# A change to a kernel

A Trainium2 kernel in raw Bass. Each change is traced through the code before it is run; then its result is given, and at the end why.

## The inputs

From the reference program:

~~~python
D_MODEL = 1024
BATCH = 1
SEQ = 512
DEPTH = 2
N_MIXERS = 2
SSM_GROUP = 16
SSM_GROUPS = D_MODEL // SSM_GROUP
SSM_STATE = 64
CONV_WIDTH = 3
FFN_HIDDEN = ((8 * D_MODEL + 3 * 256 - 1) // (3 * 256)) * 256
N_SSM_LAYERS = (DEPTH + 1) // 2
N_CONV_LAYERS = DEPTH // 2
RMS_EPS = 1e-6
DT_MIN = 1e-3
DT_MAX = 1e-1
N_ATTN_LAYERS = (DEPTH + 1) // 2
N_HGRN_LAYERS = DEPTH // 2
ATTN_HEAD_DIM = 64
ATTN_HEADS = D_MODEL // ATTN_HEAD_DIM
DILATED_PATTERNS = ((128, 1), (512, 4), (2048, 16))
N_GROUPS = len(DILATED_PATTERNS)
ROPE_THETA = 10000.0
HGRN_EXPAND = 128
HGRN_HEADS = D_MODEL // HGRN_EXPAND
HGRN_DK = HGRN_EXPAND
HGRN_DV = D_MODEL // HGRN_HEADS
HGRN_CHUNK = 64
D_FF = 4 * D_MODEL
LN_EPS = 1e-5
DEEPNORM_ALPHA = (2 * DEPTH) ** 0.25
DEEPNORM_BETA = (8 * DEPTH) ** -0.25
F32 = jnp.float32
_drawn_inputs = setup_inputs
def setup_inputs(seed=0):
    out = dict(first_inputs(seed))
    for name, value in second_inputs(seed + 1).items():
        if name != "x":
            out[name + "_2"] = value
    return out
def setup_inputs(seed=0):
    import zlib
    import numpy as np
    out = dict(_drawn_inputs(seed))
    spreads = {}
    factors = {'norm1_g': 4.498,
     'norm2_g': 6.319,
     'b_ada': 2.91,
     'ssm_a_re': 64.0,
     'ssm_a_im': 47.384,
     'ssm_log_step': 55.64,
     'ssm_b_re': 64.0,
     'ssm_b_im': 64.0,
     'ssm_c_re': 64.0,
     'ssm_c_im': 64.0,
     'final_g': 2.819,
     'hgrn_norm_g_2': 24.077,
     'lb_logits_2': 8.0}
    for name, (base, spread) in spreads.items():
        noise = np.random.default_rng([zlib.crc32(name.encode()), seed]).standard_normal(out[name].shape)
        drawn = base * np.exp(spread * noise) if base else spread * noise
        out[name] = __import__('jax').numpy.asarray(drawn.astype(out[name].dtype))
    for name, factor in factors.items():
        out[name] = (out[name] * factor).astype(out[name].dtype)
    return out
~~~

## The kernel

This version passes the check below. Parts that the changes do not touch are left out, as marked.

~~~python
import math
from contextlib import ExitStack
import numpy as np
from concourse import mybir
from concourse.alu_op_type import AluOpType as ALU
F32 = mybir.dt.float32
F32R = mybir.dt.float32r
BF16 = mybir.dt.bfloat16
I32 = mybir.dt.int32
ACT = mybir.ActivationFunctionType
AX = mybir.AxisListType
P = 128
D = 1024
T = 512
KT = D // P
# ... lines 16 to 25 left out
P_SSM = 0
P_FFN_A = P_SSM + 4
P_CONV = P_FFN_A + 17
P_CONVO = P_CONV + 8
P_FFN_B = P_CONVO + 2
P_ATTN = P_FFN_B + 17
P_ATTNO = P_ATTN + 24
P_FFN_C = P_ATTNO + 2
P_HGRN = P_FFN_C + 16
P_HGRNO = P_HGRN + 8
P_FFN_D = P_HGRNO + 2
N_PAIRS = P_FFN_D + 16
def half_width(p):
    if P_CONV <= p < P_CONVO:
        return (4 * 384, 4 * 384)
    if P_ATTN <= p < P_ATTNO:
        return {0: (2048, 2048), 1: (1024, 1024), 2: (1536, 1536)}[(p - P_ATTN) % 3]
    if P_HGRN <= p < P_HGRNO:
# ... lines 44 to 47 left out
def build(nc, xT, xU, cT, adaw, bada, norms, s5a, s5bc, s5d, wstream, convw, lnp, hgn, lbl,
          rot, masks, hmask, consts, jsel, gsel, out):
    with ExitStack() as ctx:
        masks = masks.bitcast(BF16)
        def sem(name):
            return ctx.enter_context(nc.semaphore(name))
        def sb(name, shape, dt=F32, c=ctx):
            return c.enter_context(nc.sbuf_tensor(name, shape, dt))
        X = sb("X", [P, KT, T])
        Gh = sb("Gh", [P, KT, T], F32R)
        Gl = sb("Gl", [P, KT, T], F32R)
        raw = sb("raw", [P, 2, HALF])
        cst = sb("cst", [P, 3 * P + 4])
        ident, ones_d, ones_h = cst[:, 0:P], cst[:, P:2 * P], cst[:, 2 * P:3 * P]
# ... lines 62 to 71 left out
        sq = sb("sq", [P, 2, T])
        Rn = sb("Rn", [P, T])
        PS = ctx.enter_context(nc.psum_tensor("PS", [P, 8, 512], F32))
# ... lines 75 to 100 left out
        Kf = sb("Kf", [P, 8, P], c=s5)
        u_s = sb("u_s", [P, 2, T], c=s5)
        U_s = sb("U_s", [P, 2, 8, NC_S5], c=s5)
        rt = sb("rt", [P, 4, 4 * NC_S5], c=s5)
        ZZ = sb("ZZ", [P, 2, 4 * NC_S5], c=s5)
        WW = sb("WW", [P, 2, 4 * NC_S5], c=s5)
        Xin = sb("Xin", [P, 2, 4, NC_S5 + 1], c=s5)
        Yi = sb("Yi", [64, 8, 8, 16], c=s5)
        yv = sb("yv", [P, T], c=s5)
        yg = sb("yg", [P, T], c=s5)
        s5.close()
        Hh = sb("Hh", [P, KT, T], F32R)
        Hl = sb("Hl", [P, KT, T], F32R)
        Wh = sb("Wh", [P, 2, 2 * HALF], F32R)
        Wl = sb("Wl", [P, 2, 2 * HALF], F32R)
# ... lines 116 to 121 stand in the diff
        MK1 = sb("MK1", [P, 256], BF16, c=at)
        QK = sb("QK", [P, 6, T], c=at)
        V = sb("V", [P, 4, 3 * P], c=at)
        swp = mu
        Pr = nv[:, :, :].rearrange("p a t -> p (a t)")[:, 0:768]
        PT = nv[:, :, :].rearrange("p a t -> p (a t)")[:, 768:1536]
        sm = sb("sm", [P, 2, 4], c=at)
        at.close()
        hg = ExitStack()
        HM = sb("HM", [P, 4, P], c=hg)
        RST = sb("RST", [P, T], c=hg)
        HQ, HKD, HKE, HS0, HS1 = (sb(n, [P, T], c=hg) for n in ("HQ", "HKD", "HKE", "HS0", "HS1"))
        Hq = (HQ, sq[:, 1, :])
        Hkd = (HKD, tmp[:, 1, :])
        Hke = (HKE, tmp[:, 2, :])
        Hf = (HS1, nv[:, 0, :])
        Hb = (HS0, tmp[:, 0, :])
        Heb = (tmp[:, 3, :], nv[:, 2, :])
        Hemb = (mu, nv[:, 1, :])
        HkT = (HS0, mu)
        Ham = (HS1, tmp[:, 0, :])
        Hv = (nv[:, 0, :], nv[:, 2, :])
        Hln = (nv[:, 1, :], HS0)
# ... lines 145 to 154 left out
        consts_in = sem("consts_in")
        x_in = sem("x_in")
        xu_in = sem("xu_in")
        late_in = sem("late_in")
        raw_in = [sem("raw_in0"), sem("raw_in1")]
        ada_used = sem("ada_used")
        ada2_in = [sem("ada2_in0"), sem("ada2_in1")]
        ada2_used, c2_in, c2_act = sem("ada2_used"), sem("c2_in"), sem("c2_act")
        split_h = sem("split_h")
        split_l = sem("split_l")
        acc_ready = sem("acc_ready")
        free_act = sem("free_act")
        free_dve = sem("free_dve")
        out_done = sem("out_done")
        v_ord = sem("v_ord")
# ... lines 170 to 175 stand in the diff
        nm_v = sem("nm_v")
        nm_r0 = sem("nm_r0")
        nm_t = sem("nm_t")
        nm_h = sem("nm_h")
        nm_l = sem("nm_l")
        class Order:
            def __init__(self, eng, s):
                self.eng, self.s, self.n = eng, s, 0
            def step(self, ins):
                ins.then_inc(self.s, 1)
                self.n += 1
            def sync(self):
                self.eng.wait_ge(self.s, self.n)
            def link(self, ins):
                self.step(ins)
                self.sync()
        s5_s = {n: sem("s5_" + n) for n in (
            "fir", "mods", "cact", "ab", "sel", "rn", "ru", "abu", "tab", "e", "f", "tr", "ftc", "kx", "kf", "inc",
            "xin", "inter", "yi", "y", "yv", "g", "gh", "gl", "u", "prm_a", "prm_v")}
        lb_diff, lb_done = sem("lb_diff"), sem("lb_done")
        hid_t = sem("hid_t")
        hid_f = sem("hid_f")
        hid_h = sem("hid_h")
        hid_l = sem("hid_l")
        at_s = {n: sem("at_" + n) for n in ("swap", "swf", "qk", "v", "s", "max", "p", "pn", "pt", "ptc", "o", "otl")}
        hg_s = {n: sem("hg_" + n) for n in (
# ... lines 202 to 204 left out
            "ln",
# ... lines 206 to 213 left out
            "kt",
# ... lines 215 to 219 left out
            "sq",
# ... lines 221 to 228 left out
        HID = {"A": 0, "CV": 22, "B": 30, "C": 52, "D": 84}
        @block.sync
        def _(sp):
# ... lines 232 to 235 left out
            sp.dma_start(X[:, :, :], xT).then_inc(x_in, 16)
# ... lines 237 to 261 left out
            load_run(P_CONV, P_CONVO)
            load_run(P_CONVO, P_FFN_B)
# ... lines 264 to 266 left out
            sp.wait_ge(nm_x, 8 * 4)
# ... lines 268 to 272 left out
                for q in range(3):
                    load(P_ATTN + 3 + 3 * i + q, half_width(P_ATTN + q))
            load_run(P_ATTNO, P_HGRN)
            load(P_HGRN, half_width(P_HGRN))
            load(P_HGRN + 1, half_width(P_HGRN + 1))
            sp.wait_ge(nm_x, 8 * 6)
            for dst, src in ((HM[:, :, :], hmask[:, 0:4 * P].rearrange("p (r k) -> p r k", r=4)), (RST[:, :], hmask[:, 4 * P:4 * P + T])):
                sp.dma_start(dst, src).then_inc(late_in, 16)
            with sp.Fori(0, 3) as i:
                for q in range(2):
                    load(P_HGRN + 2 + 2 * i + q, half_width(P_HGRN + q))
            load_run(P_HGRNO, N_PAIRS)
            sp.wait_ge(nm_l, 8 * 8)
            sp.dma_start(out, X[:, :, :]).then_inc(out_done, 16)
            sp.wait_ge(out_done, 16)
# ... lines 288 to 302 stand in the diff
            last.then_inc(s5_s["sel"], 1)
            pe.wait_ge(s5_s["rn"], 1)
            rr = Rn[0:1, :].rearrange("p (c j) -> p j c", j=CL)
            for j in range(CL):
                last = mm(PS[:, 2, 0:NC_S5], JS[:, j, :], rr[:, j, :], start=j == 0, stop=j == CL - 1)
            last.then_inc(s5_s["ru"], 1)
            pe.wait_ge(s5_s["abu"], 1)
            def s5_lags(t):
                b = t % 2
                pe.wait_ge(s5_s["f"], t + 1)
                if t:
                    pe.wait_ge(s5_s["ftc"], t)
                for c in range(2):
                    for i in range(4):
                        last = nc.tensor.transpose(PS[:, 1 + c, i * P:(i + 1) * P], Ft[:, b, c, i, :, :].rearrange("p j h -> p (j h)"), ident)
# ... lines 318 to 321 left out
                for e in range(2):
                    r = slice(64 * e, 64 * e + 64)
                    for c in range(2):
                        last = mm(PS[r, 3, :], Bb[r, b, c, :], Et[r, b, c, 0:8, :, :].rearrange("p l i h -> p (l i h)"),
                                  start=c == 0, stop=c == 1)
                last.then_inc(s5_s["kx"], 1)
            def s5_increments(t):
# ... lines 329 to 333 left out
                for i in range(4):
                    for e in range(2):
                        for c in range(2):
                            last = mm(PS[64 * e:64 * e + 64, 4, c * 256 + i * 64:c * 256 + i * 64 + 64],
# ... lines 338 to 341 left out
            for t in range(KT):
# ... lines 343 to 348 left out
                for l in range(CL):
                    last = mm(yp[:, :, l:CL], Kf[:, l, :], uv[:, :, 0:CL - l], start=l == 0, stop=False, skip_group_check=True)
# ... lines 351 to 356 left out
                for g in range(8):
                    e, i = g // 4, g % 4
                    r = slice(64 * e, 64 * e + 64)
                    for c in range(2):
                        last = mm(PS[0:64, 5 + g // 4, (g % 4) * P:(g % 4) * P + P], Xin[r, c, i, 0:NC_S5],
                                  Et[r, b, c, 1:9, i, :], start=c == 0, stop=c == 1)
                last.then_inc(s5_s["inter"], 1)
                if t + 1 < KT:
                    s5_increments(t + 1)
                pe.wait_ge(s5_s["yi"], t + 1)
                for j in range(CL):
                    last = mm(yp[:, :, j], Yi[:, j, :, :].rearrange("p g h -> p (g h)"), ident[0:64, 0:64], start=False, stop=j == CL - 1, skip_group_check=True)
                last.then_inc(s5_s["y"], 1)
            def wait_pair(p):
                pe.wait_ge(split_l, 2 * p + 2)
# ... lines 372 to 378 stand in the diff
                    if ready is not None and m == 0:
                        ready(k)
                    c0 = (k // 4) * HALF + (k % 4) * w + m * P
                    o = PS[:, 4 * s + m, :]
                    mm(o, Wh[:, s, c0:c0 + P], xl[:, k, :], start=k == 0, stop=False)
                    mm(o, Wl[:, s, c0:c0 + P], xh[:, k, :], start=False, stop=False)
                    last = mm(o, Wh[:, s, c0:c0 + P], xh[:, k, :], start=False, stop=k == kt - 1)
                    if k == kt - 1:
                        last.then_inc(acc_ready, 1 if m < nt - 1 else 5 - nt)
                if by_k:
                    for k in range(lead):
                        for m in range(nt):
                            one(k, m)
                    for m in range(nt):
                        for k in range(lead, kt):
                            one(k, m)
                else:
# ... lines 396 to 403 stand in the diff
                return lambda k: pe.wait_ge(hid_l, first + k + 1)
            def swiglu(p0, n, name):
                h0 = HID[name]
                p, done = p0, 0
                for ci, tiles in enumerate(DFF_CHUNKS0):
                    for j in range(tiles // 2):
                        first = ci == 0 and j == 0
                        product(p, p % 2, KT, 4, Hh, Hl, by_k=first, ready=after_norm(n) if first else None)
# ... lines 412 to 418 stand in the diff
                    done += tiles
            def sq_relu(p0, n, name, ln):
                h0 = HID[name]
                for ci in range(4):
                    for j in range(4):
                        p = p0 + 4 * ci + j
                        first = ci == 0 and j == 0
# ... lines 426 to 454 stand in the diff
            pe.wait_ge(late_in, 16 * 9)
            for un in range(8):
                p = P_ATTN + 3 * un
                product(p, p % 2, KT, 4, Hh, Hl, by_k=un == 0, ready=after_norm(4) if un == 0 else None)
                if un:
                    pe.wait_ge(at_s["otl"], 2 * un)
                product(p + 1, (p + 1) % 2, KT, 2, Hh, Hl)
                p2 = p + 2
                s = p2 % 2
                wait_pair(p2)
                for r in range(4):
                    for perm, n0, n1 in ((False, 0, P), (True, P, 3 * P)):
                        for k in range(KT):
                            c0 = (k // 4) * HALF + (k % 4) * 384
                            o = PS[:, 4 * s + r, n0:n1]
                            mm(o, tokens(Hl, k, r, perm), Wh[:, s, c0 + n0:c0 + n1], start=k == 0, stop=False)
                            mm(o, tokens(Hh, k, r, perm), Wl[:, s, c0 + n0:c0 + n1], start=False, stop=False)
                            last = mm(o, tokens(Hh, k, r, perm), Wh[:, s, c0 + n0:c0 + n1], start=False, stop=k == KT - 1)
                    last.then_inc(acc_ready, 1)
                sb0, tb0 = 4 * (1 - s), 4 * s
                pe.wait_ge(free_act, p2)
                pe.wait_ge(free_dve, p2)
                pe.wait_ge(at_s["qk"], 6 * (un + 1))
                def scores(g):
# ... lines 479 to 486 left out
                    mm(PS[:, b, :], identb[:, :], MK0[:, r, :], start=True, stop=False)
                    mm(PS[:, b, :], q[0], QK[rows, 1, :], start=False, stop=True)
                    mm(PS[:, b + 1, 0:256], identb[:, :], MK1[:, :], start=True, stop=False, skip_group_check=True)
                    mm(PS[:, b + 1, 0:P], q[1], k[1], start=False, stop=False, skip_group_check=True)
                    mm(PS[:, b + 1, P:2 * P], q[2], k[2], start=False, stop=True, skip_group_check=True).then_inc(at_s["s"], 1)
                scores(0)
                def outputs(g):
# ... lines 494 to 496 left out
                    for j in range(6):
                        v = V[:, j, 64 * h:64 * h + 64] if j < 4 else V[:, r, (j - 3) * P + 64 * h:(j - 3) * P + 64 * h + 64]
                        last = mm(PS[64 * h:64 * h + 64, tb0 + 2 + h, r * P:(r + 1) * P], v, PT[:, j * P:(j + 1) * P], start=j == 0, stop=j == 5)
                    last.then_inc(at_s["o"], 1)
                for g in range(8):
                    if g < 7:
                        scores(g + 1)
                    if g:
                        outputs(g - 1)
                    tot = 8 * un + g
                    pe.wait_ge(at_s["pn"], tot + 1)
                    if g == 0:
                        pe.wait_ge(at_s["v"], un + 1)
                    if g == 0 and un:
                        pe.wait_ge(at_s["ptc"], tot)
                    for j in range(6):
                        last = nc.tensor.transpose(PS[:, tb0 + j // 4, (j % 4) * P:(j % 4) * P + P], Pr[:, j * P:(j + 1) * P], ident)
# ... lines 514 to 520 stand in the diff
                p = P_HGRN + 2 * un
                product(p, 0, KT, 4, Hh, Hl, by_k=un == 0, ready=after_norm(6) if un == 0 else None, lead=6)
                wait_pair(p + 1)
                for r in range(4):
                    for k in range(KT):
                        c0 = (k // 4) * HALF + (k % 4) * 256
                        o = PS[:, 4 + r, 0:256]
                        tk = slice(r * P, (r + 1) * P)
                        mm(o, Hl[:, k, tk], Wh[:, 1, c0:c0 + 256], start=k == 0, stop=False)
                        mm(o, Hh[:, k, tk], Wl[:, 1, c0:c0 + 256], start=False, stop=False)
                        last = mm(o, Hh[:, k, tk], Wh[:, 1, c0:c0 + 256], start=False, stop=k == KT - 1)
                    last.then_inc(acc_ready, 1)
                for h in range(2):
                    g = 2 * un + h
                    if h == 0:
# ... lines 536 to 540 left out
                    last.then_inc(hg_s["kt"], 1)
                    for r in range(4):
                        last = mm(PS[:, 4 * h, r * P:(r + 1) * P], Hkd[h][:, r * P:(r + 1) * P], Hq[h][:, r * P:(r + 1) * P], start=True, stop=True)
                    last.then_inc(hg_s["a"], 1)
                for h in range(2):
# ... lines 546 to 549 left out
                    for c in range(7):
                        rows = slice(64 * (c % 2), 64 * (c % 2) + 64)
                        last = mm(PS[:, 4 * h + 2 + c % 2, (c // 2) * P:(c // 2) * P + P], kT[rows, c // 2, :], vh[rows, c // 2, :], start=True, stop=True)
                    last.then_inc(hg_s["kv"], 1)
                for h in range(2):
                    g = 2 * un + h
                    vh = HV[:, :, h * P:(h + 1) * P]
                    pe.wait_ge(hg_s["am"], g + 1)
                    pe.wait_ge(hg_s["st"], g + 1)
                    am = Ham[h][:, :].rearrange("p (r i) -> p r i", r=4)
                    for r in range(4):
                        mm(PS[:, 4 * h, r * P:(r + 1) * P], vh[:, r, :], am[:, r, :], start=True, stop=False, skip_group_check=True)
                        for c in (2 * r, 2 * r + 1):
                            if c:
                                last = mm(PS[:, 4 * h, c * 64:c * 64 + 64], SS[:, c - 1, :], Hq[h][:, c * 64:c * 64 + 64],
                                          start=False, stop=c % 2 == 1, skip_group_check=True)
                    last.then_inc(hg_s["o"], 1)
                    if h == 0:
                        pe.wait_ge(hg_s["sq"], g + 1)
                        mm(PS[:, 1, :], ones_h, sq[:, 0, :], start=True, stop=True).then_inc(hg_s["ms"], 1)
# ... lines 570 to 588 stand in the diff
                A(Rn[:, :], nv[:, 1, :], ACT.Exp, scale=-0.5).then_inc(nm_r0, 1)
            def split(p, widths):
                s = p % 2
                for h in range(2):
                    act.wait_ge(raw_in[h], 16 * (N_ADA // 2 + p + 1))
                    if h == 0 and p >= 2:
                        act.wait_ge(acc_ready, 4 * (p - 1))
                    nc.scalar.copy(Wh[:, s, h * HALF:h * HALF + widths[h]], raw[:, h, 0:widths[h]]).then_inc(split_h, 1)
            def ahead(p):
# ... lines 598 to 604 stand in the diff
                for k in range(KT):
                    act.wait_ge(nm_t, 8 * (n - 1) + k + 1)
                    if shift is None:
                        nc.scalar.copy(Hh[:, k, :], X[:, k, :]).then_inc(nm_h, 1)
                    else:
                        A(Hh[:, k, :], tmp[:, k % 4, :], ACT.Identity, bias=shift(k)).then_inc(nm_h, 1)
            act.wait_ge(consts_in, 160)
            A(c_act[:, :], c_act[:, :], ACT.Silu).then_inc(s5_s["cact"], 1)
            act.wait_ge(s5_s["prm_v"], 1)
            A(prm[:, 10, :], prm[:, 9, :], ACT.Sin).then_inc(s5_s["prm_a"], 1)
            A(prm[:, 11, :], prm[:, 9, :], ACT.Sin, scale=0.5).then_inc(s5_s["prm_a"], 1)
            act.wait_ge(x_in, 16)
            squares(0)
            act.wait_ge(nm_v, 1)
            o.link(A(yv[:, :], yg[:, :], ACT.Ln))
            A(u_s[:, 0, :], yv[:, :], ACT.Exp, scale=-0.5).then_inc(nm_r0, 1)
# ... lines 621 to 626 left out
            for t in range(KT):
                if t + 1 < KT:
                    s5_ft(t + 1)
                act.wait_ge(s5_s["inter"], t + 1)
                if t:
                    act.wait_ge(s5_s["y"], t)
                nc.scalar.copy(Yi[:, :, :, :].rearrange("p j g h -> p g j h"),
                               PS[0:64, 5:7, :].rearrange("p b (g j h) -> p (b g) j h", g=4, j=8)).then_inc(s5_s["yi"], 1)
                act.wait_ge(s5_s["yv"], t + 1)
                if t:
                    act.wait_ge(s5_s["gl"], t)
                o.link(A(yg[:, :], yv[:, :], ACT.Gelu_apprx_tanh))
                nc.scalar.copy(Gh[:, t, :], yg[:, :]).then_inc(s5_s["gh"], 1)
            act.wait_ge(s5_s["gl"], KT)
            act.wait_ge(s5_s["y"], KT)
            act.wait_ge(s5_s["mods"], 1)
            split(0, half_width(0))
# ... lines 644 to 649 stand in the diff
                    act.wait_ge(acc_ready, 4 * p + 3 + m)
                    A(tmp[:, m, :], PS[:, 4 * (p % 2) + 2 + m, :], ACT.Sigmoid).then_inc(hid_t, 1)
                act.wait_ge(hid_t, 2 * j + 2)
                act.sem_inc(free_act, 1)
            norm(1, lambda k: MODS[:, 24 + k:25 + k])
            hc = [8, 0]
            def act_free(n_hid_t):
                act.wait_ge(hid_t, n_hid_t)
                act.sem_inc(free_act, 1)
            def up_pair(p, func, g0, nt):
                ahead(p)
                for m in range(nt):
                    t = hc[1] + m
                    act.wait_ge(acc_ready, 4 * p + m + 1)
                    if t >= 4:
                        act.wait_ge(hid_l, t - 3)
                    A(tmp[:, t % 4, :], PS[:, 4 * (p % 2) + m, :], func).then_inc(hid_t, 1)
                hc[0] += nt
                act_free(hc[0])
                for m in range(nt):
                    t = hc[1] + m
                    act.wait_ge(hid_f, 8 + t + 1)
                    nc.scalar.copy(Gh[:, g0 + m, :], tmp[:, t % 4, :]).then_inc(hid_h, 1)
                hc[1] += nt
            def down_pair(p):
                ahead(p)
                act.sem_inc(free_act, 1)
            def swiglu(p0):
                p = p0
                for tiles in DFF_CHUNKS0:
                    for j in range(tiles // 2):
# ... lines 681 to 686 left out
            A(c_act2[:, :], c_act2[:, :], ACT.Silu).then_inc(c2_act, 1)
# ... lines 688 to 690 left out
            o.link(A(LB[:, 3, :], LB[:, 2, :], ACT.Sigmoid, scale=-1.0))
            A(LB[:, 2, :], LB[:, 2, :], ACT.Sigmoid).then_inc(lb_done, 1)
            for j in range(8):
# ... lines 694 to 698 left out
                A(tmp[:, 2, :], PS[:, 4 * (p % 2) + 1, :], ACT.Identity).then_inc(hid_t, 1)
# ... lines 700 to 702 left out
                nc.scalar.copy(Gh[:, j, :], tmp[:, 3, :]).then_inc(hid_h, 1)
                hc[1] += 1
            for j in range(2):
                down_pair(P_CONVO + j)
# ... lines 707 to 710 left out
            for un in range(8):
                p = P_ATTN + 3 * un
                for q in range(3):
                    ahead(p + q)
                    s = (p + q) % 2
                    if q == 2:
# ... lines 717 to 719 left out
                        act.sem_inc(free_act, 1)
# ... lines 721 to 730 left out
                    act.sem_inc(free_act, 1)
                for g in range(8):
# ... lines 733 to 737 left out
                    A(Pr[:, :], PS[:, b:b + 2, :].rearrange("p b n -> p (b n)")[:, 0:768], ACT.Exp, bias=sm[:, 0, g % 4:g % 4 + 1],
# ... lines 739 to 743 left out
            for j in range(2):
                down_pair(P_ATTNO + j)
# ... lines 746 to 756 left out
            for un in range(4):
# ... lines 758 to 761 left out
                for h in range(2):
                    act.wait_ge(acc_ready, 4 * p + 1 + h)
                    A(Hf[h][:, :], PS[:, h, :], ACT.Sigmoid).then_inc(hg_s["sf"], 1)
                    A(Hemb[h][:, :], PS[:, h, :], ACT.Sigmoid, scale=-1.0).then_inc(hg_s["sf"], 1)
                for h in range(2):
                    act.wait_ge(hg_s["f"], 2 * un + h + 1)
                    A(Hf[h][:, :], Hf[h][:, :], ACT.Ln).then_inc(hg_s["ln"], 1)
                for h in range(2):
                    g = 2 * un + h
                    act.wait_ge(hg_s["b"], g + 1)
                    A(Heb[h][:, :], Hb[h][:, :], ACT.Exp).then_inc(hg_s["ex"], 1)
                    act.wait_ge(hg_s["k1"], g + 1)
                    A(Hemb[h][:, :], Hb[h][:, :], ACT.Exp, scale=-1.0).then_inc(hg_s["ex"], 1)
                    act.wait_ge(hg_s["bd"], g + 1)
                    A(Hf[h][:, :], Hf[h][:, :], ACT.Exp).then_inc(hg_s["ex"], 1)
                act.wait_ge(hg_s["ex"], 6 * un + 6)
                for h in range(2):
                    act.wait_ge(acc_ready, 4 * p + 3 + h)
                    A(Hb[h][:, :], PS[:, 2 + h, :], ACT.Sigmoid).then_inc(hg_s["sg"], 1)
# ... lines 781 to 783 left out
                for h in range(2):
                    g = 2 * un + h
                    act.wait_ge(hg_s["ke"], g + 1)
                    act.wait_ge(hg_s["kt"], g + 1)
                    nc.scalar.copy(HkT[h][:, :], PS[:, 4 * h + 1, :]).then_inc(hg_s["ktc"], 1)
                for h in range(2):
                    g = 2 * un + h
                    act.wait_ge(hg_s["o"], g + 1)
                    A(sq[:, h, :], PS[:, 4 * h, :], ACT.Square).then_inc(hg_s["sq"], 1)
                    nc.scalar.copy(Hkd[h][:, :], PS[:, 4 * h, :]).then_inc(hg_s["oc"], 1)
                    act.wait_ge(hg_s["oc"], g + 1)
                    act.sem_inc(free_act, 1)
                for h in range(2):
                    act.wait_ge(hg_s["v2"], 2 * un + h + 1)
                    o.step(A(Hln[h][:, :], Hv[h][:, :], ACT.Ln))
                o.sync()
                for h in range(2):
                    A(Hr[h][:, :], Hln[h][:, :], ACT.Exp, scale=-0.5).then_inc(hg_s["r0"], 1)
                for h in range(2):
                    g = 2 * un + h
                    act.wait_ge(hg_s["on"], g + 1)
                    nc.scalar.copy(Gh[:, g, :], Hon[:, :]).then_inc(hg_s["gh"], 1)
            for j in range(2):
# ... lines 807 to 812 stand in the diff
        def _(dve):
            o = Order(dve, v_ord)
            V_ = nc.vector
            TT, TS, STT = V_.tensor_tensor, V_.tensor_scalar, V_.scalar_tensor_tensor
            link, step, sync = o.link, o.step, o.sync
            def low(p, widths):
                s = p % 2
                for h in range(2):
                    dve.wait_ge(split_h, 2 * p + h + 1)
                    w = slice(h * HALF, h * HALF + widths[h])
                    TT(Wl[:, s, w], raw[:, h, 0:widths[h]], Wh[:, s, w].bitcast(F32), ALU.subtract).then_inc(split_l, 1)
            def ahead(p):
                if p + 1 < N_PAIRS:
                    low(p + 1, half_width(p + 1))
            def newton(r, v, a, b):
# ... lines 828 to 945 left out
            dve.wait_ge(nm_mm, 8)
# ... lines 947 to 965 left out
            def s5_u(t):
# ... lines 967 to 969 left out
                link(STT(u_s[:, b, :], X[:, t, :], AB_f[:, 0, t:t + 1], Rn[:, :], ALU.mult, ALU.mult))
# ... lines 971 to 994 left out
            for t in range(KT):
# ... lines 996 to 1018 left out
                dve.sem_inc(s5_s["xin"], 1)
                if t + 1 < KT:
                    s5_u(t + 1)
                    s5_kf(t + 1)
                ada(8 + 2 * t)
                ada(9 + 2 * t)
                if t + 2 < KT:
                    s5_uu(t + 2)
                dve.wait_ge(s5_s["y"], t + 1)
                if t:
                    dve.wait_ge(s5_s["gh"], t)
                STT(yv[:, :], u_s[:, b, :], S5D[:, t:t + 1], PS[:, 7, :], ALU.mult, ALU.add).then_inc(s5_s["yv"], 1)
                dve.wait_ge(s5_s["gh"], t + 1)
                TT(Gl[:, t, :], yg[:, :], Gh[:, t, :].bitcast(F32), ALU.subtract).then_inc(s5_s["gl"], 1)
            dve.wait_ge(ada_used, N_ADA)
# ... lines 1034 to 1043 stand in the diff
                    v = PS[:, 4 * (p % 2) + m, :]
                    STT(tmp[:, 2 + m, :], v, MODS[:, 16 + t:17 + t], tmp[:, m, :], ALU.mult, ALU.mult).then_inc(hid_f, 1)
# ... lines 1046 to 1051 stand in the diff
                if ln is not None:
# ... lines 1053 to 1062 stand in the diff
                        step(TT(tmp[:, k % 4, :], X[:, k, :], mu[:, :], ALU.subtract))
                dve.wait_ge(nm_r0, n + 1)
                newton(Rn[:, :], nv[:, 2, :], nv[:, 0, :], nv[:, 1, :])
                def scaled(k):
                    if ln is not None:
                        if k >= AHEAD:
                            link(TT(tmp[:, k % 4, :], X[:, k, :], mu[:, :], ALU.subtract))
                        STT(tmp[:, k % 4, :], tmp[:, k % 4, :], gain(k), Rn[:, :], ALU.mult, ALU.mult).then_inc(nm_t, 1)
                    elif bias is None:
                        STT(X[:, k, :], X[:, k, :], gain(k), Rn[:, :], ALU.mult, ALU.mult).then_inc(nm_t, 1)
                    else:
                        STT(tmp[:, k % 4, :], X[:, k, :], gain(k), Rn[:, :], ALU.mult, ALU.mult).then_inc(nm_t, 1)
                def lowp(k):
                    hh = Hh[:, k, :].bitcast(F32)
                    if ln is not None:
                        dve.wait_ge(nm_t, 8 * (n - 1) + k + 1)
                        if last:
                            TS(X[:, k, :], tmp[:, k % 4, :], bias(k), None, ALU.add).then_inc(nm_l, 1)
                            return
                        link(TS(X[:, k, :], tmp[:, k % 4, :], bias(k), None, ALU.add))
                        dve.wait_ge(nm_h, 8 * (n - 1) + k + 1)
                        TT(Hl[:, k, :], X[:, k, :], hh, ALU.subtract).then_inc(nm_l, 1)
                    elif bias is None:
                        dve.wait_ge(nm_h, 8 * (n - 1) + k + 1)
                        TT(Hl[:, k, :], X[:, k, :], hh, ALU.subtract).then_inc(nm_l, 1)
# ... lines 1088 to 1096 left out
            def hidden_out(t, g):
                dve.wait_ge(hid_h, t + 1)
                TT(Gl[:, g, :], tmp[:, t % 4, :], Gh[:, g, :].bitcast(F32), ALU.subtract).then_inc(hid_l, 1)
# ... lines 1100 to 1106 left out
                    else:
                        step(ins)
            def up_swiglu(p, g0):
                ahead(p)
                for m in range(2):
                    t = hc[1] + m
                    dve.wait_ge(hid_t, hc[0] + m + 1)
                    dve.wait_ge(acc_ready, 4 * p + 3 + m)
                    TT(tmp[:, t % 4, :], PS[:, 4 * (p % 2) + 2 + m, :], tmp[:, t % 4, :], ALU.mult).then_inc(hid_f, 1)
                dve.wait_ge(hid_f, 8 + hc[1] + 2)
                dve.sem_inc(free_dve, 1)
                for m in range(2):
                    hidden_out(hc[1] + m, g0 + m)
                hc[0] += 2
                hc[1] += 2
# ... lines 1122 to 1127 stand in the diff
                        step(ins)
# ... lines 1129 to 1139 stand in the diff
                if final is None:
                    sync()
                else:
                    dve.wait_ge(nm_x, 8 * (final - 1) + m0 + 4)
                dve.sem_inc(free_dve, 1)
            def swiglu(p0, g2, n):
                p = p0
                if p0 == P_FFN_A:
                    dve.wait_ge(c2_act, 1)
                for tiles in DFF_CHUNKS0:
                    for j in range(tiles // 2):
                        up_swiglu(p, 2 * j)
                        if P_FFN_A <= p < P_FFN_A + 12:
                            ada2(2 * (p - P_FFN_A))
                            ada2(2 * (p - P_FFN_A) + 1)
                        p += 1
                    for d in range(2):
                        down(p, 4 * d, lambda k, ps: STT(X[:, k, :], ps, MODS[:, g2 + k:g2 + k + 1], X[:, k, :], ALU.mult, ALU.add),
                             n if tiles == DFF_CHUNKS0[2] else None)
# ... lines 1159 to 1162 left out
            def deepnorm(first):
                if first:
                    return lambda k, ps: STT(X[:, k, :], X[:, k, :], ALPHA, ps, ALU.mult, ALU.add)
                return lambda k, ps: TT(X[:, k, :], X[:, k, :], ps, ALU.add)
            def sq_relu(p0, n):
                for ci in range(4):
                    for j in range(2):
# ... lines 1170 to 1175 left out
                        dve.sem_inc(free_dve, 1)
# ... lines 1177 to 1195 left out
            for j in range(8):
# ... lines 1197 to 1208 left out
                dve.sem_inc(free_dve, 1)
                dve.wait_ge(hid_h, t + 1)
                TT(Gl[:, j, :], tmp[:, 3, :], Gh[:, j, :].bitcast(F32), ALU.subtract).then_inc(hid_l, 1)
                hc[0] += 1
                hc[1] += 1
            for j in range(2):
                down(P_CONVO + j, 4 * j, lambda k, ps: STT(X[:, k, :], ps, MODS[:, 64 + k:65 + k], X[:, k, :], ALU.mult, ALU.add), 3)
# ... lines 1216 to 1220 left out
            for un in range(8):
                p = P_ATTN + 3 * un
                for q in range(3):
                    ahead(p + q)
                    s = (p + q) % 2
                    if q == 2:
                        dve.sem_inc(free_dve, 1)
# ... lines 1228 to 1237 left out
                    dve.sem_inc(free_dve, 1)
                def head_out(h):
# ... lines 1240 to 1242 left out
                    hi = Gh[rows, un, :].rearrange("p (n r) -> p r n", r=4)
                    link(V_.tensor_copy(hi, src))
                    TT(Gl[rows, un, :].rearrange("p (n r) -> p r n", r=4), src, hi.bitcast(F32), ALU.subtract).then_inc(at_s["otl"], 1)
                for g in range(8):
# ... lines 1247 to 1250 left out
                    link(V_.reduce_max(sm[:, 0, sl], PS[:, b:b + 2, :].rearrange("p b n -> p (b n)")[:, 0:768], AX.X))
# ... lines 1252 to 1258 left out
            for j in range(2):
                down(P_ATTNO + j, 4 * j, deepnorm(True), 5, True)
            norm(5, lambda k: LNP[:, 0, k:k + 1], lambda k: LNP[:, 1, k:k + 1], LN_EPS, ln=0)
            sq_relu(P_FFN_C, 6)
            norm(6, lambda k: LNP[:, 2, k:k + 1], lambda k: LNP[:, 3, k:k + 1], LN_EPS, ln=1)
            dve.wait_ge(late_in, 16 * 11)
            dve.wait_ge(lb_done, 1)
            for un in range(4):
# ... lines 1267 to 1275 left out
                for h in range(2):
                    g = 2 * un + h
                    dve.wait_ge(hg_s["ln"], g + 1)
# ... lines 1279 to 1313 left out
                for h in range(2):
# ... lines 1315 to 1319 left out
                    dve.sem_inc(free_dve, 1)
                for h in range(2):
# ... lines 1322 to 1327 left out
                    TT(Gl[:, g, :], Hon[:, :], Gh[:, g, :].bitcast(F32), ALU.subtract).then_inc(hg_s["gl"], 1)
            for j in range(2):
                down(P_HGRNO + j, 4 * j, deepnorm(True), 7, True)
            norm(7, lambda k: LNP[:, 4, k:k + 1], lambda k: LNP[:, 5, k:k + 1], LN_EPS, ln=2)
            sq_relu(P_FFN_D, 8)
            norm(8, lambda k: LNP[:, 6, k:k + 1], lambda k: LNP[:, 7, k:k + 1], LN_EPS, ln=3, last=True)
        @block.gpsimd
        def _(pool):
# ... lines 1336 to 1341 left out
            pord = sem("pool_ord")
# ... lines 1343 to 1380 left out
def layout(x, c, norm1_g, norm2_g, w_ada, b_ada, ssm_a_re, ssm_a_im, ssm_log_step, ssm_b_re, ssm_b_im, ssm_c_re, ssm_c_im,
# ... lines 1382 to 1419 left out
    def swiglu(wi, wd):
        h = 0
        for tiles in DFF_CHUNKS0:
            for j in range(tiles // 2):
                c0 = h + 256 * j
                add(np.concatenate([wi[:, c0:c0 + 256], wi[:, FFN0 + c0:FFN0 + c0 + 256]], 1))
            for d_ in range(2):
                add(wd[h:h + tiles * P, 512 * d_:512 * d_ + 512])
            h += tiles * P
# ... lines 1429 to 1510 left out
~~~

## The check

Each version is built for the chip and then run in the instruction-level simulator with its race detector on. The run must end, and the outputs must be finite and agree with the reference within bounds. A version can fail by a data race, a semaphore race, a deadlock, NaN or inf, wrong values, a read of memory that it has not written, or a refusal by the build. The simulator fills memory that was never written with NaN and refuses most reads of bytes that still belong to an earlier tile.

## Change 1, to the kernel above

~~~diff
--- before.py
+++ after.py
@@ -116,6 +116,7 @@
         tmp = sb("tmp", [P, 4, T])
         nv = sb("nv", [P, 3, T])
         mu = sb("mu", [P, T])
+        SQA = nv[:, 1, :]
         at = ExitStack()
         ROT = tmp[:, 2:4, :]
         MK0 = sb("MK0", [P, 4, 512], BF16, c=at)
@@ -170,6 +171,7 @@
         a_ord = sem("a_ord")
         nm_x = sem("nm_x")
         nm_sq = sem("nm_sq")
+        nm_sa = sem("nm_sa")
         nm_mm = sem("nm_mm")
         nm_xs = sem("nm_xs")
         nm_mean = sem("nm_mean")
@@ -288,15 +290,20 @@
         @block.tensor
         def _(pe):
             mm = nc.tensor.matmul
-            def norm_sums(n, bank, ln, ks=None):
-                for k in range(KT) if ks is None else ks:
-                    pe.wait_ge(nm_sq, 8 * n + k + 1)
-                    mm(PS[:, bank, :], ones_d, sq[:, k % 2, :], start=k == 0, stop=k == KT - 1).then_inc(nm_mm, 1)
+            def norm_sums(n, bank, ln):
+                pe.wait_ge(nm_sa, 6 * n)
+                mm(PS[:, bank, :], ones_d, SQA, start=True, stop=False)
                 if ln is not None:
                     pe.wait_ge(nm_xs, ln + 1)
-                    mm(PS[:, bank + 1, :], ones_d, nv[:, 0, :], start=True, stop=True).then_inc(nm_mean, 1)
+                    mm(PS[:, bank + 1, :], ones_d, nv[:, 0, :], start=True, stop=False)
+                    pe.wait_ge(nm_x, 8 * n)
+                    mm(PS[:, bank + 1, :], ones_d, X[:, KT - 1, :], start=False, stop=True).then_inc(nm_mean, 1)
+                pe.wait_ge(nm_sq, 8 * n + 8)
+                mm(PS[:, bank, :], ones_d, sq[:, 1, :], start=False, stop=True).then_inc(nm_mm, 1)
             pe.wait_ge(consts_in, 160)
-            norm_sums(0, 7, None)
+            for k in range(KT):
+                pe.wait_ge(nm_sq, k + 1)
+                mm(PS[:, 7, :], ones_d, sq[:, k % 2, :], start=k == 0, stop=k == KT - 1).then_inc(nm_mm, 1)
             pe.wait_ge(s5_s["ab"], 1)
             for g8 in range(8):
                 last = mm(PS[:, 1, 16 * g8:16 * g8 + 16], GS[:, g8, :], AB_f[:, :, :].rearrange("p a t -> p (a t)"), start=True, stop=True)
@@ -372,7 +379,7 @@
                 if not isinstance(p, int) or p >= 2:
                     pe.wait_ge(free_act, p - 1)
                     pe.wait_ge(free_dve, p - 1)
-            def product(p, s, kt, nt, xh, xl, by_k=False, ready=None, between=None, lead=4):
+            def product(p, s, kt, nt, xh, xl, by_k=False, ready=None, lead=4):
                 wait_pair(p)
                 w = nt * P
                 def one(k, m):
@@ -396,8 +403,6 @@
                     for m in range(nt):
                         for k in range(kt):
                             one(k, m)
-                        if between is not None:
-                            between(m)
             def after_norm(n):
                 return lambda k: pe.wait_ge(nm_l, 8 * (n - 1) + k + 1)
             def after_hidden(first):
@@ -412,7 +417,7 @@
                         p += 1
                     for d in range(2):
                         if d == 1 and ci == 2:
-                            last_product(p, n + 1, tiles, DOWN)
+                            last_product(p, n + 1, tiles)
                         else:
                             product(p, p % 2, tiles, 4, Gh, Gl, by_k=d == 0, ready=after_hidden(h0 + done) if d == 0 else None)
                         p += 1
@@ -426,29 +431,23 @@
                         if j < 2:
                             product(p, j % 2, KT, 4, Hh, Hl, by_k=first, ready=after_norm(n) if first else None, lead=6)
                         elif j == 3 and ci == 3:
-                            last_product(p, n + 1, KT, DOWN, ln)
+                            last_product(p, n + 1, KT, ln)
                         else:
                             product(p, j % 2, KT, 4, Gh, Gl, by_k=j == 2, ready=after_hidden(h0 + 8 * ci) if j == 2 else None)
-            def last_product(p, n, kt, done, ln=None):
-                bank = 4 * ((p + 1) % 2)
-                def sums(m):
-                    if m == 1:
-                        pe.wait_ge(free_act, p)
-                        pe.wait_ge(free_dve, p)
-                    if m in done:
-                        norm_sums(n, bank, None, done[m])
-                product(p, p % 2, kt, 4, Gh, Gl, between=sums)
-                norm_sums(n, bank, ln, range(max(max(r) for r in done.values()) + 1, KT))
-            DOWN = {1: range(0, 2), 2: range(2, 4), 3: range(4, 6)}
+            def last_product(p, n, kt, ln=None):
+                product(p, p % 2, kt, 4, Gh, Gl)
+                pe.wait_ge(free_act, p)
+                pe.wait_ge(free_dve, p)
+                norm_sums(n, 4 * ((p + 1) % 2), ln)
             for j in range(3):
                 product(P_SSM + j, j % 2, KT, 4, Gh, Gl, by_k=j == 0,
                         ready=(lambda k: pe.wait_ge(s5_s["gl"], k + 1)) if j == 0 else None)
-            last_product(P_SSM + 3, 1, KT, {3: range(0, 6)})
+            last_product(P_SSM + 3, 1, KT)
             swiglu(P_FFN_A, 1, "A")
             for j in range(8):
                 product(P_CONV + j, (P_CONV + j) % 2, KT, 3, Hh, Hl, by_k=j == 0, ready=after_norm(2) if j == 0 else None)
             product(P_CONVO, P_CONVO % 2, KT, 4, Gh, Gl, by_k=True, ready=after_hidden(HID["CV"]))
-            last_product(P_CONVO + 1, 3, KT, DOWN)
+            last_product(P_CONVO + 1, 3, KT)
             swiglu(P_FFN_B, 3, "B")
             def tokens(x, k, r, perm):
                 return x[:, k, r * P:(r + 1) * P] if not perm else x[:, k, :].rearrange("p (n r) -> p r n", r=4)[:, r, :]
@@ -514,7 +513,7 @@
                     last.then_inc(at_s["pt"], 1)
                 outputs(7)
             product(P_ATTNO, P_ATTNO % 2, KT, 4, Gh, Gl, by_k=True, ready=lambda k: pe.wait_ge(at_s["otl"], 2 * (k + 1)))
-            last_product(P_ATTNO + 1, 5, KT, DOWN, 0)
+            last_product(P_ATTNO + 1, 5, KT, 0)
             sq_relu(P_FFN_C, 5, "C", 1)
             pe.wait_ge(late_in, 16 * 11)
             for un in range(4):
@@ -570,19 +569,23 @@
                 pe.wait_ge(hg_s["sq"], 2 * un + 2)
                 mm(PS[:, 5, :], ones_h, sq[:, 1, :], start=True, stop=True).then_inc(hg_s["ms"], 1)
             product(P_HGRNO, P_HGRNO % 2, KT, 4, Gh, Gl, by_k=True, ready=lambda k: pe.wait_ge(hg_s["gl"], k + 1))
-            last_product(P_HGRNO + 1, 7, KT, DOWN, 2)
+            last_product(P_HGRNO + 1, 7, KT, 2)
             sq_relu(P_FFN_D, 7, "D", 3)
         @block.scalar
         def _(act):
             o = Order(act, a_ord)
             A = nc.scalar.activation
-            def squares(n):
-                for k in range(KT):
+            def squares(n, ks=range(KT)):
+                for k in ks:
                     if n:
                         act.wait_ge(nm_x, 8 * (n - 1) + k + 1)
-                    if 8 * n + k >= 2:
-                        act.wait_ge(nm_mm, 8 * n + k - 1)
-                    A(sq[:, k % 2, :], X[:, k, :], ACT.Square).then_inc(nm_sq, 1)
+                    if n == 0 and k >= 2:
+                        act.wait_ge(nm_mm, k - 1)
+                    if n and k < 2:
+                        act.wait_ge(nm_mm, 7 + n)
+                    if n and k >= 3:
+                        act.wait_ge(nm_sa, 6 * (n - 1) + k - 2)
+                    A(SQA if n and k == 0 else sq[:, k % 2, :], X[:, k, :], ACT.Square).then_inc(nm_sq, 1)
             def rsqrt_estimate(n):
                 act.wait_ge(nm_v, n + 1)
                 o.link(A(nv[:, 1, :], nv[:, 2, :], ACT.Ln))
@@ -598,7 +601,8 @@
                 if p + 1 < N_PAIRS:
                     split(p + 1, half_width(p + 1))
             def norm(n, shift=None):
-                squares(n)
+                nc.scalar.preload_act_table_set("natural_log_exp_and_others")
+                squares(n, range(KT) if n > 1 else range(6, KT))
                 if n == 2:
                     act.wait_ge(s5_s["mods"], 2)
                 rsqrt_estimate(n)
@@ -644,6 +648,8 @@
             for j in range(4):
                 p = P_SSM + j
                 ahead(p)
+                if j:
+                    squares(1, range(2 * j - 2, 2 * j))
                 for m in range(2):
                     if j:
                         act.wait_ge(hid_f, 2 * (j - 1) + m + 1)
@@ -807,6 +813,7 @@
                 down_pair(P_HGRNO + j)
             norm(7, lambda k: LNP[:, 5, k:k + 1])
             sq_relu(P_FFN_D)
+            nc.scalar.preload_act_table_set("natural_log_exp_and_others")
             squares(8)
             rsqrt_estimate(8)
         @block.vector
@@ -1034,10 +1041,19 @@
             link(TT(MODS[:, 16:48], MODS[:, 16:48], bada_s[:, 16:48], ALU.add))
             link(STT(AM[:, 1, :], MODS[:, 32:40], 1.0, NRM[:, 1, :], ALU.add, ALU.mult))
             dve.sem_inc(s5_s["mods"], 1)
+            def add_square(n, k):
+                if 1 <= k < KT - 1:
+                    dve.wait_ge(nm_sq, 8 * n + k + 1)
+                    if k > 1:
+                        dve.wait_ge(nm_sa, 6 * (n - 1) + k - 1)
+                    TT(SQA, SQA, sq[:, k % 2, :], ALU.add).then_inc(nm_sa, 1)
             low(0, half_width(0))
             for j in range(4):
                 p = P_SSM + j
                 ahead(p)
+                if j:
+                    add_square(1, 2 * j - 2)
+                    add_square(1, 2 * j - 1)
                 for m in range(2):
                     t = 2 * j + m
                     dve.wait_ge(hid_t, t + 1)
@@ -1046,6 +1062,7 @@
                     dve.wait_ge(hid_f, t + 1)
                     TT(X[:, t, :], X[:, t, :], tmp[:, 2 + m, :], ALU.add).then_inc(nm_x, 1)
                 dve.sem_inc(free_dve, 1)
+            add_square(1, 6)
             def norm(n, gain, bias, eps, ln=None, last=False):
                 AHEAD = 3
                 bank = 4 * ((LAST[n] + 1) % 2)
@@ -1053,10 +1070,10 @@
                     dve.wait_ge(nm_mean, ln + 1)
                     link(V_.tensor_copy(mu[:, :], PS[:, bank + 1, :]))
                     link(STT(nv[:, 0, :], mu[:, :], -1.0, mu[:, :], ALU.mult, ALU.mult))
-                    dve.wait_ge(nm_mm, 8 * n + 8)
+                    dve.wait_ge(nm_mm, 8 + n)
                     STT(nv[:, 2, :], PS[:, bank, :], eps, nv[:, 0, :], ALU.add, ALU.add).then_inc(nm_v, 1)
                 else:
-                    dve.wait_ge(nm_mm, 8 * n + 8)
+                    dve.wait_ge(nm_mm, 8 + n)
                     TS(nv[:, 2, :], PS[:, bank, :], eps, None, ALU.add).then_inc(nm_v, 1)
                 if ln is not None:
                     for k in range(AHEAD):
@@ -1122,6 +1139,9 @@
             def down(p, m0, add, final=None, ln=False):
                 ahead(p)
                 for m in range(4):
+                    if final is not None and m0 == 4:
+                        for k in range(1, 4) if m == 0 else (3 + m,):
+                            add_square(final, k)
                     dve.wait_ge(acc_ready, 4 * p + m + 1)
                     ins = add(m0 + m, PS[:, 4 * (p % 2) + m, :])
                     if final is None:
@@ -1129,11 +1149,11 @@
                         continue
                     ins.then_inc(nm_x, 1)
                     k = m0 + m
-                    if ln and k:
+                    if ln and 1 <= k < KT - 1:
                         dve.wait_ge(nm_x, 8 * (final - 1) + k + 1)
                         sync()
                         ins = TT(nv[:, 0, :], X[:, 0, :] if k == 1 else nv[:, 0, :], X[:, k, :], ALU.add)
-                        if k < KT - 1:
+                        if k < KT - 2:
                             step(ins)
                         else:
                             ins.then_inc(nm_xs, 1)
~~~

### Trace

1. The hunks in order.
- `SQA = nv[:, 1, :]`: a name for 512 fp32 columns that already exist. No new space.
- `nm_sa`: a new semaphore.
- `norm_sums`: eight matmuls on `ones_d` become two into `bank` (SQA, then `sq[:, 1, :]`). With `ln` there are two into `bank + 1` (`nv[:, 0, :]`, `X[:, 7, :]`). Norm 0 keeps its own loop of eight into bank 7.
- `product` loses `between`; `last_product` runs the product, waits `free_act` and `free_dve` at p, then sums.
- `squares`: new waits, and k = 0 goes to SQA for n > 0.
- `norm` on act: a table preload; norm 1 does only k = 6, 7 there, since k = 0..5 move into the SSM loop.
- DVE: `add_square`, its calls in the SSM loop and in `down`, `nm_mm` targets of `8 + n`, and the running X sum cut to k = 1..6.

2. Counts of `nm_mm`. Norm 0 gives 8 and each later norm gives 1, so norm n ends at 8 + n. DVE waits `8 + n`. Act waits `7 + n` before k < 2: 8 at n = 1, 15 at n = 8. Each is the end of norm n-1. The printed wait `dve.wait_ge(nm_mm, 8)` for norm 0 still fits.

3. Counts of `nm_sa`. `1 <= k < KT - 1` gives k = 1..6, so 6 per norm. PE waits `6 * n`: 6 at n = 1, 48 at n = 8. Only DVE increments it.

4. Is every square summed once? k = 0 is written to SQA, k = 1..6 are added to it, and k = 7 sits in `sq[:, 1, :]`, since 7 % 2 = 1. PE multiplies both into `bank`, start=True then stop=True, on the same columns. The total is eight squares.

5. Reuse of the two sq slots.
- k = 3 overwrites slot 1, last read by add 1: its wait is 6(n-1)+1, exactly that add.
- k = 4 waits +2, k = 6 waits +4 (add 4, slot 0), and k = 7 waits +5 (add 5, slot 1).
- k = 2 has no wait of its own. Slot 0 was last read by add 6 of norm n-1, which precedes that norm's PE sum and so `nm_mm` 7+n, already waited for at k = 0. At n = 1 the earlier reader is PE in norm 0, covered by `nm_mm` 8.

6. Read-after-write on SQA. Add 1 waits `nm_sq` 8n+2, so squares 0 and 1 have landed. Add k > 1 waits `nm_sa` 6(n-1)+k-1, the completion of add k-1. That matters because the Trainium skill's Vector engine page says the drain does not make a same-engine read-after-write safe; here a semaphore stands between each pair.

7. Does anyone else still hold `nv[:, 1, :]` when square 0 lands?
- `rsqrt_estimate` writes it after `nm_v`, which follows `nm_mm` and thus the PE read. `newton` uses it as scratch, before Rn is used and long before the next `nm_x`.
- Attention: Pr is nv columns 0..767 and PT is 768..1535, both overlapping SQA. Square 0 of norm 5 needs `nm_x` 33, which needs `acc_ready` of P_ATTNO, which PE issues after `outputs(7)`. The TensorE page of the Trainium skill has matmuls complete in program order, so both reads are over.
- HGRN: `Hemb[1]` and `Hln[0]` are this row. Square 0 of norm 7 needs a P_HGRNO result, which needs all `hg_s["gl"]`.
- s5 overlay: act passes `gl` 8, `y` 8 and `mods` 1 before `split(0)`, and SQA is first written at j = 1. The s5 allocations and the pool code are partly left out.

8. SSM loop by hand.
- j = 0: DVE raises `nm_x` to 2.
- j = 1: act squares 0, 1 (`nm_x` 1, 2; `nm_mm` 8), `nm_sq` 10. DVE add 0 does nothing, add 1 waits 10, `nm_sa` 1.
- j = 2: act squares 2, 3; k = 3 needs `nm_sa` 1. DVE adds 2, 3.
- j = 3: squares 4, 5 need `nm_sa` 2 and 3, both given at DVE's j = 2. Adds 4, 5 follow.
- After: act squares 6, 7 need `nm_x` 7, 8 and `nm_sa` 4, 5. DVE's `add_square(1, 6)` waits `nm_sq` 15 and gives 6.
DVE's `ahead` wants only act's split, which precedes the squares in each trip. No cycle.

9. Could `down` lock up when `m0 == 4`? At m = 0 DVE runs `low(p + 1)`, then adds 1, 2, 3. Act's last `down_pair` does `split(p + 1)` (`acc_ready` 4p, from pair p-1), then enters `norm`, where squares 0..3 need X tiles 0..3, stored by the preceding down with m0 = 0. Square 3 needs add 1, which DVE issues first. At m = 1, add 4 needs square 4, hence X[4] from m = 0 and add 2. At m = 3, add 6 needs X[6] from m = 2 and add 4. Square 7 needs X[7] and add 5. Act and DVE step forward alternately.
SP waits `nm_x` 48 only after loading P_HGRN and P_HGRN + 1, so FFN_C's last split is served. The loads just before its `nm_x` 32 wait are left out, and the change does not move them.

10. PE side. The removed m == 1 waits reappear after the product: `free_act` p and `free_dve` p mean pairs 0..p-1 are evacuated, and p-1 used the same four banks as `bank = 4 * ((p + 1) % 2)`. DVE concurrently reads banks `4 * (p % 2) + m`, the other half. For p = 3 both counts reach 3 from j = 0..2. `product` for p + 1 reuses `bank` only behind `ready(0)` on `nm_l`, after DVE has consumed the sums.

11. The mean. `nm_xs` is now given at k = 6 (`k < KT - 2` steps 1..5). `nv[:, 0, :]` holds X0..X6 and PE adds X7 after `nm_x` 8n, so eight tiles in all. Is X7 rewritten under that read? DVE's norm first waits `nm_mean`, attached to that very matmul. DVE then reads `bank + 1` while PE may be writing `bank`: different banks, so no collision by the PSUM page. Interleaving two groups in separate banks leaves each zero region alone.

12. Operands: SQA, X, sq and `ones_d` are all fp32 in SBUF on 128 partitions; SQA, the X tile and the sq slot are 512 columns each, one bank of output. `TT(SQA, SQA, sq…)` is a same-address in-place add over full partitions, which is legal. `final` is 2 only for the 6-tile chunk: 17 pairs are 4+4+3 up plus 6 down, so the third chunk's size is distinct.

13. `preload_act_table_set("natural_log_exp_and_others")`: the Trainium skill's ScalarE page names this set with exp and ln. It does not describe this call. It touches no tensor and changes no semaphore, and the build places a load before any activation whose function is missing.

14. Weighing: the accumulator and slot counts agree at first, middle and last trips, and no wait cycle was found. The riskiest new access is square 0 overwriting SQA, which also holds Ln scratch, Pr/PT and HGRN data; `act.wait_ge(nm_mm, 7 + n)` with `nm_x` closes it. The remaining doubt is the preload call and the unseen overlays. The forecast is a pass.

Verdict before the run: it passes the check (chance of passing: 87 in 100).

### Result

The version passed the check. It also gave the right result on a Trainium2 chip.

## Why change 1 passed

A near version deadlocked:

~~~text
DeadlockException: Deadlock detected!
simulate(): machine quiescent with 6 timeline(s) still parked — deadlock:
  Core 0: SP waits for DVE, DVE waits for ACT, ACT waits for SP.
  The program has branches, so an instruction said to be still to come may never run.
  Core 0: SP is stuck at I-21812 (FusedRegOps, just before kernel.py:253): split_l (Sem113) is 4 and must be >= 5. DVE I-17976 (TensorTensor, kernel.py:827) would add 1, but comes 2 instructions after I-17973, where DVE is stuck; 227 more instructions would add to it.
[cut]
~~~

From that version to this one (the hunks that bear on the fault; 2 others are left out):

~~~diff
--- before.py
+++ after.py
@@ -603,5 +602,6 @@
                     split(p + 1, half_width(p + 1))
             def norm(n, shift=None):
-                squares(n)
+                nc.scalar.preload_act_table_set("natural_log_exp_and_others")
+                squares(n, range(KT) if n > 1 else range(6, KT))
                 if n == 2:
                     act.wait_ge(s5_s["mods"], 2)
@@ -649,4 +649,6 @@
                 p = P_SSM + j
                 ahead(p)
+                if j:
+                    squares(1, range(2 * j - 2, 2 * j))
                 for m in range(2):
                     if j:
@@ -1049,4 +1052,7 @@
                 p = P_SSM + j
                 ahead(p)
+                if j:
+                    add_square(1, 2 * j - 2)
+                    add_square(1, 2 * j - 1)
                 for m in range(2):
                     t = 2 * j + m
@@ -1056,6 +1062,6 @@
                     dve.wait_ge(hid_f, t + 1)
                     TT(X[:, t, :], X[:, t, :], tmp[:, 2 + m, :], ALU.add).then_inc(nm_x, 1)
-                    add_square(1, t)
                 dve.sem_inc(free_dve, 1)
+            add_square(1, 6)
             def norm(n, gain, bias, eps, ln=None, last=False):
                 AHEAD = 3
@@ -1134,4 +1140,7 @@
                 ahead(p)
                 for m in range(4):
+                    if final is not None and m0 == 4:
+                        for k in range(1, 4) if m == 0 else (3 + m,):
+                            add_square(final, k)
                     dve.wait_ge(acc_ready, 4 * p + m + 1)
                     ins = add(m0 + m, PS[:, 4 * (p % 2) + m, :])
@@ -1149,5 +1158,4 @@
                         else:
                             ins.then_inc(nm_xs, 1)
-                    add_square(final, k)
                 if final is None:
                     sync()
~~~

The easiest break was the new ACT–DVE dependence: `add_square` on DVE waits for a square that ACT issues. It must not stand ahead of a `low` that ACT needs before it reaches that square, since SP waits for `split_l` before it refills `raw`, and ACT's `split` waits for `raw_in`.

The near version ran `add_square(1, t)` right after each X update, while ACT issued all norm 1 squares after the SSM loop. At t = 1 DVE wants `nm_sq` 10, with only norm 0's 8 given. `low` for pairs 0 and 1 had made `split_l` 4. SP needs 5, the first half of `low(2)`, which DVE issues just after its stall. ACT passes j = 1 and likely stops at j = 2 in `split(3)` on `raw_in`. This fits "SP waits for DVE, DVE waits for ACT, ACT waits for SP". The exact ACT instruction is not printed.

Here ACT runs `squares(1, range(2 * j - 2, 2 * j))` after its `ahead(p)`, and DVE adds the same pair after its own `ahead(p)`. In `down`, `if final is not None and m0 == 4:` holds the adds until the last pair's `low` is issued and ACT can leave its last `split`. The old `down` placement does not show the same cycle in the printed code: in the first down pair `ahead(p)` issues `low(p + 1)` before any add, which is all that SP needs from DVE to load the pair of ACT's last `split`, and ACT then reaches the squares. No run tests that placement alone. The deciding rule is from the code: each engine meets its waits in program order.

The trace in hindsight. Step 8 decided it: it runs the SSM loop, where the near version failed, and finds no cycle. Step 9 does the same for `down` and also holds.

Step 5 is false for n = 7: "Slot 0 was last read by add 6 of norm n-1". HGRN reuses it, and PE later reads it in `mm(PS[:, 1, :], ones_h, sq[:, 0, :]`. Slot 1 is also reused there, as `Hq[1]`. All `hg_s["gl"]` counts precede the P_HGRNO product that feeds `nm_x`, so the ordering still holds.

The other counts recompute. Step 13's doubt on the preload call is settled by the pass and the chip run for this kernel. Step 7 left part of the s5 overlay and pool code unread, and step 9 the SP loads.

To carry over. When one engine's accumulation step is made to wait on another's result, place both after the buffer-recycling work of that trip, and check that no third engine needs the blocked engine's next release before the producer can reach its instruction.
